# A change to a kernel

A Trainium2 kernel in raw Bass. Each change is traced through the code before it is run; then its result is given, and at the end why.

## The inputs

From the reference program:

~~~python
D_MODEL = 1024
BATCH = 1
SEQ = 4096
DEPTH = 1
CHUNK = 64
N_MIXERS = 4
HEAD_DIM = 64
W_MIX = D_MODEL
N_HEADS = W_MIX // HEAD_DIM
N_KV_HEADS = 4
KV_W = N_KV_HEADS * HEAD_DIM
SWA_WINDOW = 128
SWA_PREV_CHUNKS = SWA_WINDOW // CHUNK - 1
CHUNK_PREV = 8
REL_CLIP = 128
CONV_WIDTH = 3
N_MEM = 256
MEM_HEADS = 4
MEM_HEAD_DIM = 128
MEM_W = MEM_HEADS * MEM_HEAD_DIM
BRANCH_W = W_MIX + MEM_W
DECAY_LORA = 64
ICLR_LORA = 64
RWKV_HEADS = N_HEADS
RWKV_HEAD_DIM = HEAD_DIM
GN_EPS = 64e-5
NORM_EPS = 1e-6
NEG_INF = -1e30
P_A = 3 * W_MIX
P_B = W_MIX + 2 * KV_W
P_C = 3 * W_MIX
P_D = 3 * W_MIX + DECAY_LORA + ICLR_LORA
P_MIX = (P_A, P_B, P_C, P_D)
kernel_name = 'interleaved_chunk_causal_hybrid_trunk'
_drawn_inputs = setup_inputs
def setup_inputs(seed: int = 0) -> dict:
    key = jax.random.key(seed)
    ks = jax.random.split(key, 26)
    f32 = jnp.float32
    def nrm(k, shape, scale):
        return jax.random.normal(k, shape, f32) * scale
    n_a, n_b, n_c, n_d = _n_of(0), _n_of(1), _n_of(2), _n_of(3)
    extra = BRANCH_W + MEM_W
    return {
        'x': nrm(ks[0], (BATCH, SEQ, D_MODEL), 1.0),
        'mem': nrm(ks[1], (BATCH, N_MEM, D_MODEL), 1.0),
        'pre_norm': 1.0 + nrm(ks[2], (DEPTH, D_MODEL), 0.1),
        'post_norm': 1.0 + nrm(ks[3], (DEPTH, D_MODEL), 0.1),
        'mem_norm': 1.0 + nrm(ks[4], (DEPTH, D_MODEL), 0.1),
        'w_mem_kv': nrm(ks[5], (DEPTH, D_MODEL, 2 * MEM_W), D_MODEL ** -0.5),
        'w_out': nrm(ks[6], (DEPTH, BRANCH_W, D_MODEL), BRANCH_W ** -0.5),
        'w_in_a': nrm(ks[7], (n_a, D_MODEL, P_A + extra), D_MODEL ** -0.5),
        'conv_a': nrm(ks[8], (n_a, CONV_WIDTH, W_MIX), CONV_WIDTH ** -0.5),
        'w_in_b': nrm(ks[9], (n_b, D_MODEL, P_B + extra), D_MODEL ** -0.5),
        'sinks_b': nrm(ks[10], (n_b, N_HEADS), 1.0),
        'w_in_c': nrm(ks[11], (n_c, D_MODEL, P_C + extra), D_MODEL ** -0.5),
        'relbias_c': nrm(ks[12], (n_c, N_HEADS, 2 * REL_CLIP + 1), 0.5),
        'w_in_d': nrm(ks[13], (n_d, D_MODEL, P_D + extra), D_MODEL ** -0.5),
        'mu_d': jax.random.uniform(ks[14], (n_d, P_D), f32, 0.0, 1.0),
        'w0_d': jax.random.uniform(ks[15], (n_d, W_MIX), f32, -2.0, 4.0),
        'w2_d': nrm(ks[16], (n_d, DECAY_LORA, W_MIX), DECAY_LORA ** -0.5),
        'a0_d': nrm(ks[17], (n_d, W_MIX), 0.5),
        'a2_d': nrm(ks[18], (n_d, ICLR_LORA, W_MIX), ICLR_LORA ** -0.5),
        'kk_d': 0.85 + nrm(ks[19], (n_d, W_MIX), 0.1),
        'ka_d': 1.0 + nrm(ks[20], (n_d, W_MIX), 0.1),
        'rk_d': nrm(ks[21], (n_d, W_MIX), 0.1),
        'lnw_d': 1.0 + nrm(ks[22], (n_d, W_MIX), 0.1),
        'lnb_d': nrm(ks[23], (n_d, W_MIX), 0.02),
    }
def setup_inputs(seed=0):
    import zlib
    import numpy as np
    out = dict(_drawn_inputs(seed))
    spreads = {}
    factors = {'mem_norm': 7.083}
    for name, (base, spread) in spreads.items():
        noise = np.random.default_rng([zlib.crc32(name.encode()), seed]).standard_normal(out[name].shape)
        drawn = base * np.exp(spread * noise) if base else spread * noise
        out[name] = __import__('jax').numpy.asarray(drawn.astype(out[name].dtype))
    for name, factor in factors.items():
        out[name] = (out[name] * factor).astype(out[name].dtype)
    return out
~~~

## The kernel

This version passes the check below. Parts that the changes do not touch are left out, as marked.

~~~python
from contextlib import ExitStack
import concourse.bass as bass
from concourse import mybir
P = 128
D = 1024
SEQ = 4096
T = 512
NT = SEQ // T
SUB = T // P
KT = D // P
HK = KT // 2
CONV = 3
HALO = CONV - 1
MH = 4
HD = 128
NM = 256
# ... lines 17 to 19 left out
HALF = 512
EPS = 1e-6
SCALE = HD ** -0.5
MACROS = NT // 2
PAIRS = 20
PRODUCTS = 7
ALL_PAIRS = MACROS * PAIRS
# ... lines 27 to 30 left out
R1, R5, R6, R3, R7, R2, R4, M0, M1 = range(PRODUCTS + 2)
SLOTS = 4
CHUNKS = 6
UNIT = 2 * HALF
X_AFTER = {2: 0, 3: 2, 4: 1, 5: 3}
OUT = MACROS
OUT_PAIRS = NT * SUB // 2
LAST_PAIR = ALL_PAIRS + OUT_PAIRS - 1
FIRST_ORDER = [R1, R5, R6, R3, R7, R2, R4, M0, M1]
OUT_ORDER = [R1, R5, R6, R3, M0, R7, R2, M1, R4]
OUT_STEPS = [(ALL_PAIRS + j, r) for j in range(OUT_PAIRS) for r in (OUT_ORDER if j else FIRST_ORDER)]
# ... lines 42 to 50 stand in the diff
KV_UNIT = {}
for _p in range(ALL_PAIRS):
    for _r in range(PRODUCTS):
        UNIT_OF[_p, _r] = len(UNIT_OF) + len(KV_UNIT)
        _s = (_p - (MACROS - 1) * PAIRS) * PRODUCTS + _r
        if _s in KV_AT:
            for _h in range(2):
                KV_UNIT[KV_AT.index(_s), _h] = len(UNIT_OF) + len(KV_UNIT)
FIRST_OUT = len(UNIT_OF) + len(KV_UNIT)
for _p, _r in OUT_STEPS:
    UNIT_OF[_p, _r] = len(UNIT_OF) + len(KV_UNIT)
ALL_UNITS = len(UNIT_OF) + len(KV_UNIT)
# ... lines 63 to 90 left out
def trunk(nc, x, x_t, mem, in_gains, post_g, conv, w_in, w_kv, w_conv, w_mem, out):
# ... lines 92 to 96 left out
    with ExitStack() as ctx:
        base = -(-nc.sbuf_base // 64) * 64
        KB = 1024
        def at(name, offset, shape, dt=f32):
            return nc.alloc_sbuf_tensor_at(name, [P] + list(shape), dt, offset=base + offset)
        def sem(name):
            return ctx.enter_context(nc.semaphore(name))
# ... lines 104 to 111 left out
        M_AT = Z_AT + 4 * (HALO + T) * 4
        mix = at("mix", M_AT, [4, T])
# ... lines 114 to 118 left out
        Q_AT = U_AT + 8 * KB
        sqt = at("sqt", Q_AT, [2, T])
        acc = at("acc", Q_AT + 4 * KB, [T])
        first_sq = at("first_sq", 56 * KB, [2, KT, T])
        S_AT = Q_AT + 6 * KB
        st_w = at("st_w", S_AT, [2, HALF])
        C_AT = S_AT + 4 * KB
        ones = at("ones", C_AT, [P])
        ident = at("ident", C_AT + 512, [P])
        conv_w = at("conv_w", C_AT + 1024, [KT, CONV])
        z_halo = at("z_halo", C_AT + 1152, [KT, HALO])
        gains = at("gains", C_AT + 1216, [2, KT])
        eps = at("eps", C_AT + 1280, [1])
        rmax = at("rmax", C_AT + 1312, [SUB])
        nmax = at("nmax", C_AT + 1344, [SUB])
        rsum = at("rsum", C_AT + 1376, [SUB])
        rinv = at("rinv", C_AT + 1408, [SUB])
        ysq = at("ysq", C_AT + 1440, [2, 2])
# ... lines 137 to 142 stand in the diff
        raw_kv = [raws[:, 0:2, :], raws[:, 2:4, :]]
        v_t = at("v_t", Q_AT + 4 * KB, [NM])
        k_hi = at("k_hi", X_AT, [MH, NM], f32r)
        k_lo = at("k_lo", X_AT + 4 * KB, [MH, NM], f32r)
        probs = at("probs", X_AT + 8 * KB, [2, SUB, NM])
        pt_hi = at("pt_hi", X_AT + 16 * KB, [MT, T], f32r)
        pt_lo = at("pt_lo", X_AT + 20 * KB, [MT, T], f32r)
        v_hi = at("v_hi", X_AT + 24 * KB, [MT, MH * HD], f32r)
        v_lo = at("v_lo", X_AT + 28 * KB, [MT, MH * HD], f32r)
        q_hi = at("q_hi", 136 * KB, [T], f32r)
# ... lines 153 to 155 left out
        gated_mem = at("gated_mem", Q_AT, [2, T])
        x_r = at("x_r", X_AT, [2, KT, T], f32r)
        w_raw = at("w_raw", Z_AT, [MH, HALF])
        x_zb = at("x_zb", Z_AT, [2, D])
        x_st = at("x_st", U_AT + 6 * KB, [D])
        x_res = [x_zb[:, 0, :], x_zb[:, 1, :], x_st[:]]
        XP = len(x_res)
        post_gain = at("post_gain", Q_AT + 2 * KB, [D])
        psum = ctx.enter_context(nc.psum_tensor("banks", [P, 8, HALF], f32))
# ... lines 165 to 172 stand in the diff
        probs_t = psum[:, 6:8, :]
        mem_o = psum[:, 6, :]
        bank_m = [psum[:, 4, :], psum[:, 5, :]]
        junk = psum[:, 6:8, :]
        w_split = nc.dram_tensor("w_split", [UNITS0, P, UNIT], f32, kind="Internal").ap()
        mem_kept = nc.dram_tensor("mem_kept", [NT * SUB, P, MH, P], f32, kind="Internal").ap()
        q_kept = nc.dram_tensor("q_kept", [MACROS, MH, 2, P, T], f32, kind="Internal").ap()
        m_kept = nc.dram_tensor("m_kept", [MACROS, MH, 2, P, T], f32, kind="Internal").ap()
        g_kept = nc.dram_tensor("g_kept", [NT * SUB, 2, P, HK, P], f32, kind="Internal").ap()
        consts_set = sem("consts_set")
# ... lines 183 to 195 left out
        w_lo = sem("w_lo")
        unit_done = sem("unit_done")
        first_sq_done = sem("first_sq_done")
        first_added = sem("first_added")
        sq_done = sem("sq_done")
        acc_done = sem("acc_done")
# ... lines 202 to 207 stand in the diff
        hop_lo_done = sem("hop_lo_done")
        s1_done = sem("s1_done")
        p5_done = sem("p5_done")
        u2_done = sem("u2_done")
        c12_done = sem("c12_done")
        c22_done = sem("c22_done")
# ... lines 214 to 233 left out
        c22_full = sem("c22_full")
# ... lines 235 to 248 left out
        pv_done = sem("pv_done")
        mem_gated = sem("mem_gated")
        ysq_done = sem("ysq_done")
        ysd_done = sem("ysd_done")
        yrs_done = sem("yrs_done")
        y_scaled = sem("y_scaled")
# ... lines 255 to 260 stand in the diff
        Y_OF = [Y11, Y12, Y12, Y22, Y11, Y21, Y21]
        WM_HI = [x_r[:, 0, 0:HK, :], x_r[:, 1, 0:HK, :]]
        WM_LO = [x_r[:, 0, HK:, :], x_r[:, 1, HK:, :]]
# ... lines 264 to 269 stand in the diff
        def raw_landed(eng, p, x):
            eng.wait_ge(raw_dma[PLACE[p, x]], 16 * TIMES[p, x])
        def raw_used(eng, p, x):
            if x in (X11, X21):
                eng.wait_ge(w_sum, sums_before(p, R7))
            else:
                eng.wait_ge(w_lo, BUILT[UNIT_OF[p, {X12: R2, X22: R4, G0: M0, G1: M1}[x]]] + 1)
        def done_with(p, r):
            if kind_of(p) != "y":
                return UNIT_OF[p, r]
            if p == ALL_PAIRS:
                return UNIT_OF[p, {R3: M0, R7: R7, R2: M0, R4: M1}[r]]
            return UNIT_OF[p, {R3: M0, R7: R7, R2: R2, R4: R4}[r]]
        def mix_free(eng, p):
            if p == ALL_PAIRS:
                eng.wait_ge(g_kept_dma, 32 * 4 * MACROS)
            else:
                eng.wait_ge(y_final, 2 * (p - ALL_PAIRS))
# ... lines 288 to 291 left out
        TEMP = {R3: u2, R7: p5, R2: s1}
        OF = {R3: 1, R7: 3, R2: 0, R4: 2}
# ... lines 294 to 317 left out
                    eng.wait_ge(q_kept_dma, 16 * 2 * m)
            elif row_of(p) > FIRST_C:
                eng.wait_ge(tap0_done, 4 * conv_group(p))
                eng.wait_ge(halo_out, 2 * conv_group(p))
            elif m:
                eng.wait_ge(q_kept_dma, 16 * count("q", p))
# ... lines 324 to 330 stand in the diff
                if (p, x) in WAS:
                    raw_used(sp, *WAS[p, x])
                if p < PAIRS:
                    src = w_in[p, x]
                else:
                    sub = 2 * (p - ALL_PAIRS) + (x in (X21, X22, G1))
                    if x in (G0, G1):
                        for h in range(2):
                            sp.wait_ge(mem_kept_dma[h], 16 * MH // 2 * (sub // SUB + 1))
                        src = flat(mem_kept[sub])
                    else:
                        sp.wait_ge(g_kept_dma, 32 * 4 * (sub // (2 * SUB) + 1))
                        src = flat(g_kept[sub, 1 * (x in (X22, X12))])
                sp.dma_start(raw(p, x), src).then_inc(raw_dma[PLACE[p, x]], 16)
            def load_x(n, m):
                tile, half = n % 2, n // 2
                src = x_t[2 * m + tile] if m < MACROS else w_conv[tile]
                sp.dma_start(x_in[:, tile, half * HK:(half + 1) * HK, :],
                             src[:, half * HK:(half + 1) * HK, :]).then_inc(x_dma[n], 16)
            def load_unit(u, kept):
                slot = u % SLOTS
                sp.wait_ge(unit_done, u - SLOTS + 1)
                sp.dma_start(flat(slots[:, slot, :, :].bitcast(f32)), w_split[kept]).then_inc(slot_dma[slot], 16)
# ... lines 354 to 361 left out
            for u in range(UNITS0):
                p, r = divmod(u, PRODUCTS)
                slot = u % SLOTS
                sp.wait_ge(w_lo, u + 1)
                sp.dma_start(w_split[u], flat(slots[:, slot, :, :].bitcast(f32))).then_inc(slot_kept[slot], 16)
# ... lines 367 to 372 left out
                if r == R4 and p in X_AFTER:
                    sp.wait_ge(hop_lo_done, PRODUCTS)
                    load_x(X_AFTER[p], 1)
            for n in range(SLOTS):
                sp.wait_ge(slot_kept[n], 16 * len(range(n, UNITS0, SLOTS)))
# ... lines 378 to 387 left out
            def load_m(n):
                t, h = divmod(n, MH)
                if n >= 2:
                    sp.wait_ge(mem_gated, n - 1)
                else:
                    sp.wait_ge(w_lo, UNITS0 + 2 * KV_BLOCKS)
                sp.wait_ge(m_kept_dma, 16 * 2 * (t // 2 + 1))
                sp.dma_start(m_raw[n % 2], m_kept[t // 2, h, t % 2]).then_inc(m_dma[n % 2], 16)
            for m in range(1, MACROS):
                for i in range(PAIRS):
                    p = m * PAIRS + i
                    for r in range(PRODUCTS):
# ... lines 400 to 404 left out
                        if now == 2:
                            sp.wait_ge(hop_lo_done, (m + 1) * PRODUCTS)
                            sp.dma_start(mem_in[:], mem).then_inc(mem_dma, 16)
# ... lines 408 to 421 left out
                        if step in OUT_X_AT:
                            sp.wait_ge(pv_done, HEADS)
                            load_x(OUT_X_AT[step], OUT)
                        if step == OUT_RAW_AT:
                            sp.wait_ge(mem_gated, HEADS)
                            for x in (X11, X21, X22, X12, G0, G1):
                                load_raw(ALL_PAIRS, x)
                    if i in X_AFTER and m + 1 < MACROS:
                        sp.wait_ge(hop_lo_done, (m + 1) * PRODUCTS)
                        load_x(X_AFTER[i], m + 1)
            sp.wait_ge(tap0_done, 4 * 4 * MACROS)
            sp.wait_ge(halo_out, 2 * 4 * MACROS)
            sp.dma_start(w_raw[:], w_mem[0]).then_inc(w_mem_dma[0], 16)
            sp.wait_ge(hop_lo_done, OUT * PRODUCTS + R3 + 1)
            sp.dma_start(Y22, w_mem[1]).then_inc(w_mem_dma[1], 16)
# ... lines 437 to 442 stand in the diff
            pool.dma_start(conv_w[:], conv).then_inc(small_dma, 16)
            pool.memset(ones[:], 1.0).then_inc(consts_set, 1)
            pool.memset(eps[:], EPS).then_inc(consts_set, 1)
            pool.memset(z_halo[:], 0.0).then_inc(consts_set, 1)
            pool.memset(ident[:], 0.0).then_inc(consts_set, 1)
            pool.wait_ge(consts_set, 4)
            pool.affine_select(out=ident[:], in_=ident[:], compare_op=ALU.not_equal, fill=1.0, base=0,
                               pattern=[[-1, P]], channel_multiplier=1).then_inc(consts_set, 1)
            def kept_as(kept, m, f):
                return kept[m, 2 * f:2 * f + 2].rearrange("f t p n -> p (f t) n")
            def keep(p):
# ... lines 454 to 460 left out
                if kind == "m":
                    pool.wait_ge(silu_done, 4 * (count("mg", p) + 1))
                    pool.dma_start(kept_as(m_kept, m, i), mix[:]).then_inc(m_kept_dma, 16)
                if kind == "g":
                    group = (i - FIRST_C) // 4
                    pool.wait_ge(gated, 4 * (count("g", p) + 1))
                    for f in range(2):
                        pool.dma_start(g_kept[2 * SUB * m:2 * SUB * (m + 1), group // 2, :, group % 2 * 2 + f, :].rearrange("s p n -> p s n"),
                                       flat(mix[:, 2 * f:2 * f + 2, :]).rearrange("p (s n) -> p s n", n=P)).then_inc(g_kept_dma, 16)
            def keep_gated(n):
                t, h = divmod(n, MH)
                pool.wait_ge(mem_gated, n + 1)
                pool.dma_start(mem_kept[t * SUB:(t + 1) * SUB, :, h, :].rearrange("s p n -> p s n"),
                               gated_mem[:, n % 2, :].rearrange("p (s n) -> p s n", n=P)).then_inc(mem_kept_dma[n % 2], 16)
# ... lines 475 to 484 left out
            def load_residual(n):
                if n >= XP:
                    pool.wait_ge(out_dma[n % XP], 16 * (n // XP))
                pool.dma_start(x_res[n % XP], x[n * P:(n + 1) * P, :]).then_inc(x_res_dma[n % XP], 16)
            for h in range(2):
                pool.wait_ge(mem_kept_dma[h], 16 * HEADS // 2)
            pool.dma_start(post_gain[:], post_g).then_inc(post_dma, 16)
# ... lines 492 to 504 stand in the diff
                act.wait_ge(x_dma[tile + 2 * (k // HK)], 16)
                nc.scalar.activation(first_sq[:, tile, k:k + 2, :], x_in[:, tile, k:k + 2, :],
                                     ACT.Square).then_inc(first_sq_done, 1)
            def square(tile, k):
# ... lines 509 to 525 stand in the diff
                    act.wait_ge(unit_done, u - SLOTS + 1)
                    if u < UNITS0:
                        act.wait_ge(slot_kept[slot], 16 * (u // SLOTS))
                nc.scalar.activation(slots[:, slot, 0, :], src, ACT.Copy).then_inc(w_hi, 1)
            def unit_hi(p, r):
                if r in (R1, R2, R4, M0, M1):
                    raw_landed(act, p, {R1: X11, R2: X12, R4: X22, M0: G0, M1: G1}[r])
                else:
                    act.wait_ge(w_sum, sums_before(p, r))
                build_hi(UNIT_OF[p, r], unit_source(p, r))
# ... lines 536 to 546 left out
            def operand_hi(m, r):
                if m:
                    act.wait_ge(unit_done, UNIT_OF[m * PAIRS - 1, r] + 1)
                if m == OUT and r in (R1, R3, R2):
                    act.wait_ge(x_dma[{R1: 0, R3: 3, R2: 2}[r]], 16 * (OUT + 1))
                elif r == R1:
                    act.wait_ge(normed, normed_for(m, "11"))
                elif r == R5:
                    act.wait_ge(t_made, 4 * m + 1)
                elif r == R6:
                    act.wait_ge(t_made, 4 * m + 2)
                elif r == R3:
                    act.wait_ge(normed, normed_for(m, "22"))
                elif r == R2:
                    act.wait_ge(normed, normed_for(m, "21"))
                elif r == R7:
                    act.wait_ge(t_made, 4 * m + 3)
                elif r == R4:
                    act.wait_ge(t_made, 4 * m + 4)
                nc.scalar.activation(hop_hi[:, r, :, :], Y_OF[r], ACT.Copy).then_inc(hop_hi_done, 1)
            def evacuate(p, r):
                m, kind, a = p // PAIRS, kind_of(p), bank_a[p % 2]
                if r in (R1, R5, R6):
                    act.wait_ge(unit_done, UNIT_OF[p, r] + 1)
                if r == R4:
                    act.wait_ge(unit_done, done_with(p, R4) + 1)
# ... lines 573 to 590 left out
                if kind in "mg" and r in (R3, R7, R2, R4):
# ... lines 592 to 597 left out
                    if r == R4:
                        if kind == "g" and conv_group(p):
                            act.wait_ge(gated, 4 * conv_group(p))
                        dst, src = (st[:] if kind == "g" else mix[:, OF[r], :]), a
                    else:
                        act.wait_ge({R3: c12_done, R7: c22_done, R2: c11_done}[r], p + 1)
                        src = TEMP[r][:]
                        dst = src if kind == "g" else mix[:, OF[r], :]
                    nc.scalar.activation(dst, src, ACT.Silu).then_inc(silu_done, 1)
            def keys_values(b, part):
                act.wait_ge(unit_done, KV_UNIT[b, 1] + 1)
# ... lines 609 to 624 left out
            def soften(n):
# ... lines 626 to 628 left out
                for s in range(SUB):
                    nc.scalar.activation(probs[:, n % 2, s, :], scores[:, s, :], ACT.Exp, scale=SCALE, bias=nmax[:, s:s + 1],
                                         accum_out=rsum[:, s:s + 1]).then_inc(exp_done, 1)
# ... lines 632 to 636 left out
            def attention(step):
# ... lines 638 to 642 left out
                for n in range(HEADS):
                    if step == SCORE_AT[n] + 1:
                        if n + 1 < HEADS:
                            query(n + 1)
                        soften(n)
            def memory(p, r, step):
                if 6 <= step < 6 + KT // 2:
# ... lines 650 to 656 stand in the diff
                                act.wait_ge(acc_done, added_before(NT) + max(k - 2, 0))
# ... lines 658 to 664 stand in the diff
                    for half in range(2):
# ... lines 666 to 678 stand in the diff
                m, i = divmod(p, PAIRS)
                for r in range(PRODUCTS):
                    step = i * PRODUCTS + r
                    if m + 1 == MACROS:
                        if step - 1 in KV_AT:
                            keys_values(KV_AT.index(step - 1), 0)
                        if step - 2 in KV_AT and KV_AT.index(step - 2) >= MH:
                            keys_values(KV_AT.index(step - 2), 1)
# ... lines 687 to 709 left out
            def norm_root(n):
                p = ALL_PAIRS + n // 2
                if n == 0:
                    act.wait_ge(mem_gated, HEADS)
                if n % 2 == 0:
                    act.wait_ge(c12_done, p + 1)
                    act.wait_ge(c11_done, p + 1)
                else:
                    act.wait_ge(copied, count("qcy", p) + 1)
                    act.wait_ge(c22_full, p - ALL_PAIRS + 1)
                if n >= 2:
                    act.wait_ge(ysd_done, n - 1)
                nc.scalar.activation(flat(junk), flat(mix[:, n % 2 * 2:n % 2 * 2 + 2, :]), ACT.Square,
                                     accum_out=ysq[:, n % 2, 0:1]).then_inc(ysq_done, 1)
                act.wait_ge(ysq_done, n + 1)
                if n >= 2:
                    act.wait_ge(yrs_done, n - 1)
                nc.scalar.activation(ysd[:, n % 2:n % 2 + 1], ysq[:, n % 2, 0:1], ACT.Sqrt, scale=1.0 / D,
                                     bias=eps[:]).then_inc(ysd_done, 1)
            for n, (p, r) in enumerate(OUT_STEPS):
                if r == R1 and p > ALL_PAIRS:
                    norm_root(2 * (p - ALL_PAIRS) - 1)
                if r == M1:
# ... lines 733 to 739 stand in the diff
                    operand_hi(OUT, R4)
                if n == 2:
                    act.wait_ge(w_mem_dma[0], 16)
                    act.wait_ge(hop_lo_done, OUT * PRODUCTS + R7 + 1)
                    nc.scalar.activation(WM_HI[0], w_raw[:], ACT.Copy).then_inc(w_mem_hi, 1)
                if n == 3:
# ... lines 746 to 768 stand in the diff
                    if m < OUT:
                        dve.wait_ge(normed, normed_for(m, "12"))
                    else:
                        dve.wait_ge(x_dma[0], 16 * (OUT + 1))
                        dve.wait_ge(x_dma[1], 16 * (OUT + 1))
                    dst, a, b = Y12, Y12, Y11
                elif n == 1:
                    if m < OUT:
                        dve.wait_ge(normed, normed_for(m, "22"))
# ... lines 778 to 780 left out
                    dst, a, b = Y12, Y22, Y12
                elif n == 2:
                    dve.wait_ge(t_made, 4 * m + 2)
                    dst, a, b = Y11, Y12, Y11
                else:
                    dve.wait_ge(hop_lo_done, m * PRODUCTS + R2 + 1)
                    dst, a, b = Y21, Y21, Y12
                nc.vector.tensor_tensor(dst, a, b, ALU.subtract).then_inc(t_made, 1)
# ... lines 789 to 792 left out
            def weight_sum(p, r):
                if r == R5:
                    raw_landed(dve, p, X21)
                    raw_landed(dve, p, X22)
                    if p:
                        dve.wait_ge(w_lo, BUILT[UNIT_OF[PAIRS - 1 if p == ALL_PAIRS else p - 1, R3]] + 1)
# ... lines 799 to 803 left out
                elif r == R3:
                    raw_landed(dve, p, X12)
                    dve.wait_ge(w_lo, BUILT[UNIT_OF[p, R5]] + 1)
                    dve.wait_ge(w_sum, sums_before(p, R6))
                    args = st_w[:, 0, :], raw(p, X12), st_w[:, 1, :], ALU.subtract
                else:
                    dve.wait_ge(w_lo, BUILT[UNIT_OF[p, R6]] + 1)
# ... lines 811 to 840 left out
            def add(p, r):
                kind = kind_of(p)
                dve.wait_ge(unit_done, done_with(p, r) + 1)
                if r == R3:
                    dve.wait_ge(u2_done, p + 1)
                    src, done = bank_x, c12_done
                elif r == R7:
                    dve.wait_ge(p5_done, p + 1)
                    src, done = bank_a[p % 2], c22_done
                else:
                    dve.wait_ge(s1_done, p + 1)
                    src, done = bank_b, c11_done
                dst = TEMP[r][:]
                if kind in "qc":
                    if r == R3:
                        zb_free(dve, p)
                    dst = zb[:, OF[r], HALO:]
                if kind == "y":
                    if r in (R3, R7):
                        mix_free(dve, p)
                    dst = mix[:, OF[r], :]
                nc.vector.tensor_tensor(dst, src, TEMP[r][:], ALU.add).then_inc(done, 1)
            def use(p, r):
                kind, n, group = kind_of(p), OF[r], conv_group(p)
                if r != R4:
                    src = TEMP[r][:]
                elif kind == "g":
                    src = st[:]
                else:
                    dve.wait_ge(unit_done, UNIT_OF[p, R4] + 1)
                    src = bank_a[p % 2]
# ... lines 872 to 876 left out
                if kind == "u":
                    dst, done = zb[:, n, HALO:], z_done
                    if r == R4:
                        dve.wait_ge(copied, count("qcy", p))
                else:
                    dst, done = mix[:, n, :], (b_used if kind == "b" else gated)
# ... lines 883 to 885 left out
            def convolve(p, n):
# ... lines 887 to 907 left out
                dst = mix[:, n, :]
# ... lines 909 to 919 left out
            def row_maxima(n):
                dve.wait_ge(scores_done, n + 1)
                if n:
                    dve.wait_ge(exp_done, n * SUB)
                nc.vector.tensor_reduce(rmax[:], scores, AX.X, ALU.max).then_inc(rmax_done, 1)
                dve.wait_ge(rmax_done, n + 1)
                nc.vector.tensor_scalar(nmax[:], rmax[:], -SCALE, None, ALU.mult).then_inc(nmax_done, 1)
            def soften(n):
                dve.wait_ge(exp_done, (n + 1) * SUB)
                nc.vector.reciprocal(rinv[:], rsum[:]).then_inc(rinv_done, 1)
                dve.wait_ge(rinv_done, n + 1)
                for s in range(SUB):
                    row = probs[:, n % 2, s, :]
                    nc.vector.tensor_scalar(row, row, rinv[:, s:s + 1], None, ALU.mult).then_inc(probs_done, 1)
# ... lines 934 to 937 left out
            def gate(n):
# ... lines 939 to 942 left out
                nc.vector.tensor_tensor(gated_mem[:, n % 2, :], mem_o, m_raw[n % 2], ALU.mult).then_inc(mem_gated, 1)
            def attention(step):
# ... lines 945 to 956 left out
                for n in range(HEADS):
                    if step == SCORE_AT[n] + 2:
                        soften(n)
            def memory(p, r, step):
                if 7 <= step < 7 + KT // 2:
                    for k in (2 * (step - 7), 2 * (step - 7) + 1):
                        if k == 0:
                            continue
                        dve.wait_ge(sq_done, (NT - 2) * KT + k + 1)
                        if k > 1:
# ... lines 967 to 981 stand in the diff
                if step + 1 in KV_AT:
# ... lines 983 to 1000 stand in the diff
            for k in range(HK):
                norm(1, k)
            token_sum(0, 0)
            build(0, 1)
            for k in range(HK, KT):
# ... lines 1006 to 1070 left out
            def finish(n):
                one = slice(n % 2, n % 2 + 1)
                y, row = flat(mix[:, n % 2 * 2:n % 2 * 2 + 2, :]), x_res[n % XP]
                dve.wait_ge(ysd_done, n + 1)
                nc.vector.reciprocal(yrs[:, one], ysd[:, one]).then_inc(yrs_done, 1)
                dve.wait_ge(yrs_done, n + 1)
                if n == 0:
                    dve.wait_ge(post_dma, 16)
                nc.vector.scalar_tensor_tensor(out=y, in0=y, scalar=yrs[:, one], in1=post_gain[:],
                                               op0=ALU.mult, op1=ALU.mult).then_inc(y_scaled, 1)
                dve.wait_ge(x_res_dma[n % XP], 16 * (n // XP + 1))
                dve.wait_ge(y_scaled, n + 1)
                nc.vector.tensor_tensor(row, y, row, ALU.add).then_inc(y_final, 1)
            for n, (p, r) in enumerate(OUT_STEPS):
# ... lines 1085 to 1094 left out
                if r == M1:
                    dve.wait_ge(unit_done, UNIT_OF[p, M1] + 1)
                    dve.wait_ge(c22_done, p + 1)
                    nc.vector.tensor_tensor(mix[:, 3, :], bank_m[p % 2], mix[:, 3, :], ALU.add).then_inc(c22_full, 1)
# ... lines 1099 to 1101 left out
                if n == 1:
                    operand_lo(OUT, R4)
                ahead(OUT, n)
                if n in (3, 4):
                    half = n - 3
                    dve.wait_ge(w_mem_hi, half + 1)
# ... lines 1108 to 1114 stand in the diff
                (a, b), (c, d) = left, right
# ... lines 1116 to 1130 stand in the diff
                if u in BUILT:
                    pe.wait_ge(w_lo, BUILT[u] + 1)
                else:
                    pe.wait_ge(slot_dma[u % SLOTS], 16 * LOADS[u])
            def bank_read(p):
                kind = kind_of(p)
# ... lines 1137 to 1142 left out
            def multiply(p, r):
# ... lines 1144 to 1146 left out
                dst = {R5: bank_x, R3: bank_x, R2: bank_b}.get(r, bank_a[p % 2])
# ... lines 1148 to 1169 left out
                op.then_inc(unit_done, 1)
# ... lines 1171 to 1192 left out
            def score(n):
                h = n % MH
                pe.wait_ge(q_lo_done, n + 1)
                if n:
                    pe.wait_ge(exp_done, n * SUB)
                else:
                    pe.wait_ge(kv_lo_done, KV_BLOCKS)
# ... lines 1200 to 1203 left out
            def turn(n):
                pe.wait_ge(probs_done, (n + 1) * SUB)
# ... lines 1206 to 1218 left out
            def add_memory(p, r):
# ... lines 1220 to 1224 left out
                else:
                    outputs = [(1, bank_m[p % 2], True), (0, bank_a[p % 2], False)]
                    if first:
                        pe.wait_ge(exp_done, HEADS * SUB)
                    if p - ALL_PAIRS >= 2:
                        pe.wait_ge(c22_full, p - ALL_PAIRS - 1)
                for half, dst, start in outputs:
                    if r == M1 and half == 0:
                        pe.wait_ge(c22_done, p + 1)
                    if first and r == M0:
                        pe.wait_ge(w_mem_lo, half + 1)
                    for k in range(MH):
                        g = [a[:, k * P:(k + 1) * P] for a in unit(UNIT_OF[p, r])]
                        w = [a[:, k, :] for a in (WM_HI[half], WM_LO[half])]
                        op = product(dst, g, w, start and k == 0, k == MH - 1)
# ... lines 1240 to 1246 stand in the diff
                    step = i * PRODUCTS + r
                    multiply(p, r)
                    if m + 1 < MACROS:
# ... lines 1250 to 1258 stand in the diff
                            keys_values(KV_AT.index(step))
                        for n in range(HEADS):
                            if step == TURN_AT[n]:
                                turn(n)
                            if step == SCORE_AT[n]:
                                score(n)
                        for n in range(HEADS):
# ... lines 1266 to 1310 left out
~~~

## The check

Each version is built for the chip and then run in the instruction-level simulator with its race detector on. The run must end, and the outputs must be finite and agree with the reference within bounds. A version can fail by a data race, a semaphore race, a deadlock, NaN or inf, wrong values, a read of memory that it has not written, or a refusal by the build. The simulator fills memory that was never written with NaN and refuses most reads of bytes that still belong to an earlier tile.

## Change 1, to the kernel above

~~~diff
--- before.py
+++ after.py
@@ -42,9 +42,9 @@
 OUT_X_AT = {122: 0, 123: 1, 124: 3, 125: 2}
 OUT_RAW_AT = 127
 KV_BLOCKS = 2 * MH
-KV_AT = [17 + 2 * b for b in range(KV_BLOCKS)]
+KV_AT = [18 + 2 * b for b in range(KV_BLOCKS)]
 HEADS = NT * MH
-SCORE_AT = [33 + 80 * n // (HEADS - 1) for n in range(HEADS)]
+SCORE_AT = [34 + 79 * n // (HEADS - 1) for n in range(HEADS)]
 TURN_AT = [s + 3 for s in SCORE_AT]
 WEIGH_AT = [s + 4 for s in SCORE_AT]
 UNIT_OF = {}
@@ -137,6 +137,9 @@
         yms = at("yms", C_AT + 1472, [2])
         ysd = at("ysd", C_AT + 1504, [2])
         yrs = at("yrs", C_AT + 1536, [2])
+        tok_sd = at("tok_sd", C_AT + 1568, [2, SUB])
+        tok_rs = at("tok_rs", C_AT + 1600, [2, SUB])
+        y_bias = at("y_bias", C_AT + 1632, [1])
         mem_in = at("mem_in", X_AT, [KT, NM])
         mem_hi = at("mem_hi", X_AT + 8 * KB, [KT, NM], f32r)
         mem_lo = at("mem_lo", X_AT + 16 * KB, [KT, NM], f32r)
@@ -165,8 +168,7 @@
         bank_a = [psum[:, 0, :], psum[:, 1, :]]
         bank_x = psum[:, 2, :]
         bank_b = psum[:, 3, :]
-        token_sums = psum[:, 4, :]
-        first_sums = [psum[:, 4, :], psum[:, 5, :]]
+        spread_rs = [psum[:, 4, :], psum[:, 5, :]]
         kv_out = psum[:, 5, 0:NM]
         v_turned = psum[:, 6, 0:NM]
         scores = psum[:, 4:6, :].rearrange("p a (b m) -> p (a b) m", b=2)
@@ -202,6 +204,8 @@
         sums_done = sem("sums_done")
         sd_done = sem("sd_done")
         rs_done = sem("rs_done")
+        diag_done = sem("diag_done")
+        spread_done = sem("spread_done")
         normed = sem("normed")
         t_made = sem("t_made")
         hop_hi_done = sem("hop_hi_done")
@@ -255,6 +259,9 @@
         y_final = sem("y_final")
         x_res_dma = [sem(f"x_res_dma{n}") for n in range(XP)]
         out_dma = [sem(f"out_dma{n}") for n in range(XP)]
+        out_last = sem("out_last")
+        y_gained = sem("y_gained")
+        bias_done = sem("bias_done")
         block = ctx.enter_context(nc.Block())
         Y11, Y12 = x_in[:, 0, 0:HK, :], x_in[:, 1, 0:HK, :]
         Y21, Y22 = x_in[:, 0, HK:, :], x_in[:, 1, HK:, :]
@@ -264,6 +271,8 @@
         def flat(ap):
             return ap.rearrange("p a b -> p (a b)")
         def sums_of(tile):
+            return first_sq[:, tile, 0, :] if tile < 2 else acc[:]
+        def diag_of(tile):
             return st if tile == 1 else acc
         def raw(p, x):
             return raws[:, PLACE[p, x], :]
@@ -324,7 +333,7 @@
         def normed_for(m, block):
             return 2 * KT * m + (("11", "12", "22", "21") if m == 0 else ("11", "21", "12", "22")).index(block) * HK + HK
         def prefetch_steps(m):
-            return (45, 55, 58), (66, 76, 79)
+            return (45, 55, 59), (66, 76, 80)
         @block.sync
         def _(sp):
             def load_raw(p, x):
@@ -437,6 +446,12 @@
             for p in range(ALL_PAIRS + 1, LAST_PAIR + 1):
                 for x in (X11, X21, X22, X12, G0, G1):
                     load_raw(p, x)
+            n = NT * SUB - 1
+            for half in range(2):
+                part = slice(half * HALF, (half + 1) * HALF)
+                sp.wait_ge(y_final, n + half + 1)
+                sp.dma_start(out[n * P:(n + 1) * P, part], x_res[n % XP][:, part]).then_inc(out_last, 16)
+            sp.wait_ge(out_last, 32)
         @block.gpsimd
         def _(pool):
             pool.dma_start(gains[:], in_gains).then_inc(small_dma, 16)
@@ -492,13 +507,13 @@
             pool.wait_ge(w_mem_lo, 1)
             load_residual(0)
             load_residual(1)
-            for n in range(NT * SUB):
+            for n in range(NT * SUB - 1):
                 if n + 2 < NT * SUB:
                     load_residual(n + 2)
                 pool.wait_ge(y_final, n + 1)
                 pool.dma_start(out[n * P:(n + 1) * P, :], x_res[n % XP]).then_inc(out_dma[n % XP], 16)
             for n in range(XP):
-                pool.wait_ge(out_dma[n], 16 * len(range(n, NT * SUB, XP)))
+                pool.wait_ge(out_dma[n], 16 * len(range(n, NT * SUB - 1, XP)))
         @block.scalar
         def _(act):
             def first_squares(tile, k):
@@ -509,17 +524,18 @@
                 src = x_in[:, tile % 2, k, :]
                 act.wait_ge(x_dma[tile % 2 + 2 * (k // HK)], 16 * (tile // 2 + 1))
                 if k == 0:
-                    act.wait_ge(normed, tile * KT)
-                    nc.scalar.activation(sums_of(tile)[:], src, ACT.Square).then_inc(sq_done, 1)
+                    act.wait_ge(spread_done, tile)
+                    nc.scalar.activation(acc[:], src, ACT.Square).then_inc(sq_done, 1)
                 else:
                     if added_before(tile) + k > 2:
                         act.wait_ge(acc_done, added_before(tile) + k - 2)
                     nc.scalar.activation(sqt[:, k % 2, :], src, ACT.Square).then_inc(sq_done, 1)
             def root(tile, n=T):
                 act.wait_ge(sums_done, tile + 1)
-                sums = first_sums[tile] if tile < 2 else token_sums[:, 0:n]
-                nc.scalar.activation(sums_of(tile)[:, 0:n], sums, ACT.Sqrt, scale=1.0 / D,
-                                     bias=eps[:]).then_inc(sd_done, 1)
+                if tile >= 2:
+                    act.wait_ge(rs_done, tile - 1)
+                nc.scalar.activation(tok_sd[:, tile % 2, 0:n // P], spread_rs[tile % 2][:, 0:n // P], ACT.Sqrt,
+                                     scale=1.0 / D, bias=eps[:]).then_inc(sd_done, 1)
             def build_hi(u, src):
                 slot = u % SLOTS
                 if u >= SLOTS:
@@ -650,7 +666,7 @@
                     for k in (2 * (step - 6), 2 * (step - 6) + 1):
                         act.wait_ge(mem_dma, 16)
                         if k == 0:
-                            act.wait_ge(normed, NT * KT)
+                            act.wait_ge(spread_done, NT)
                             nc.scalar.activation(acc[:, 0:NM], mem_in[:, k, :], ACT.Square).then_inc(sq_done, 1)
                         else:
                             if k > 2 or added_before(NT):
@@ -658,7 +674,7 @@
                             nc.scalar.activation(sqt[:, k % 2, 0:NM], mem_in[:, k, :], ACT.Square).then_inc(sq_done, 1)
                 if step == 12:
                     root(NT, NM)
-                if step == 15:
+                if step == 17:
                     act.wait_ge(normed, NT * KT + KT)
                     nc.scalar.activation(mem_hi[:], mem_in[:], ACT.Copy).then_inc(mem_hi_done, 1)
                 if step + 1 in KV_AT:
@@ -666,13 +682,16 @@
                         kv_hi(KV_AT.index(step + 1), half)
             act.wait_ge(consts_set, 5)
             nc.scalar.activation(ysd[:, 0:1], eps[:], ACT.Sqrt)
-            for tile in range(2):
-                for k in range(0, KT, 2):
-                    first_squares(tile, k)
+            for k in range(0, KT, 2):
+                first_squares(0, k)
+            for k in range(0, HK, 2):
+                first_squares(1, k)
             root(0)
+            for k in range(HK, KT, 2):
+                first_squares(1, k)
             unit_hi(0, 0)
+            operand_hi(0, R1)
             root(1)
-            operand_hi(0, R1)
             unit_hi(0, 1)
             operand_hi(0, R5)
             for p in range(ALL_PAIRS):
@@ -733,7 +752,7 @@
                     norm_root(2 * (p - ALL_PAIRS))
                 if r in (R1, R5, R6):
                     evacuate(p, r)
-                if UNIT_OF[p, r] == done_with(p, R4):
+                if UNIT_OF[p, r] == done_with(p, R4) and p < LAST_PAIR:
                     evacuate(p, R4)
                 ahead(OUT, n)
                 if n == 1:
@@ -746,23 +765,37 @@
                     act.wait_ge(w_mem_dma[1], 16)
                     act.wait_ge(t_made, 4 * OUT + 4)
                     nc.scalar.activation(WM_HI[1], Y22, ACT.Copy).then_inc(w_mem_hi, 1)
-            norm_root(NT * SUB - 1)
+            act.wait_ge(c22_full, OUT_PAIRS)
+            act.wait_ge(ysd_done, NT * SUB - 2)
+            nc.scalar.activation(junk[:, 0, :], mix[:, 3, :], ACT.Square, accum_out=ysq[:, 1, 0:1]).then_inc(ysq_done, 1)
+            act.wait_ge(unit_done, ALL_UNITS)
+            nc.scalar.activation(junk[:, 1, :], bank_a[LAST_PAIR % 2], ACT.Square,
+                                 accum_out=ysq[:, 1, 1:2]).then_inc(ysq_done, 1)
+            act.wait_ge(ysq_done, NT * SUB + 1)
+            act.wait_ge(bias_done, 1)
+            act.wait_ge(yrs_done, NT * SUB - 2)
+            nc.scalar.activation(ysd[:, 1:2], ysq[:, 1, 1:2], ACT.Sqrt, scale=1.0 / D, bias=y_bias[:]).then_inc(ysd_done, 1)
         @block.vector
         def _(dve):
             def add_square(tile, k, n=T):
                 dve.wait_ge(sq_done, (tile - 2) * KT + k + 1)
                 if k > 1:
                     dve.wait_ge(acc_done, added_before(tile) + k - 1)
-                dst = sums_of(tile)[:, 0:n]
-                nc.vector.tensor_tensor(dst, sqt[:, k % 2, 0:n], dst, ALU.add).then_inc(acc_done, 1)
+                nc.vector.tensor_tensor(acc[:, 0:n], sqt[:, k % 2, 0:n], acc[:, 0:n], ALU.add).then_inc(acc_done, 1)
             def inverse(tile, n=T):
                 dve.wait_ge(sd_done, tile + 1)
-                dst = sums_of(tile)[:, 0:n]
-                nc.vector.reciprocal(dst, dst).then_inc(rs_done, 1)
+                if tile >= 2:
+                    dve.wait_ge(diag_done, SUB * (tile - 1))
+                rs = tok_rs[:, tile % 2, :]
+                nc.vector.reciprocal(rs[:, 0:n // P], tok_sd[:, tile % 2, 0:n // P]).then_inc(rs_done, 1)
+                dve.wait_ge(rs_done, tile + 1)
+                for c in range(n // P):
+                    nc.vector.tensor_scalar(diag_of(tile)[:, c * P:(c + 1) * P], ident[:], rs[:, c:c + 1], None,
+                                            ALU.mult).then_inc(diag_done, 1)
             def norm(tile, k):
-                dve.wait_ge(rs_done, tile + 1)
+                dve.wait_ge(spread_done, tile + 1)
                 row = x_in[:, tile % 2, k, :]
-                nc.vector.scalar_tensor_tensor(out=row, in0=row, scalar=gains[:, 0, k:k + 1], in1=sums_of(tile)[:],
+                nc.vector.scalar_tensor_tensor(out=row, in0=row, scalar=gains[:, 0, k:k + 1], in1=spread_rs[tile % 2],
                                                op0=ALU.mult, op1=ALU.mult).then_inc(normed, 1)
             def token_sum(m, n):
                 if n == 0:
@@ -967,15 +1000,15 @@
                             dve.wait_ge(acc_done, added_before(NT) + k - 1)
                         nc.vector.tensor_tensor(acc[:, 0:NM], sqt[:, k % 2, 0:NM], acc[:, 0:NM],
                                                 ALU.add).then_inc(acc_done, 1)
-                if step == 12:
+                if step == 13:
                     inverse(NT, NM)
-                if 13 <= step < 15:
-                    dve.wait_ge(rs_done, NT + 1)
-                    for k in range(HK * (step - 13), HK * (step - 13) + HK):
+                if 15 <= step < 17:
+                    dve.wait_ge(spread_done, NT + 1)
+                    for k in range(HK * (step - 15), HK * (step - 15) + HK):
                         row = mem_in[:, k, :]
-                        nc.vector.scalar_tensor_tensor(out=row, in0=row, scalar=gains[:, 1, k:k + 1], in1=acc[:, 0:NM],
+                        nc.vector.scalar_tensor_tensor(out=row, in0=row, scalar=gains[:, 1, k:k + 1], in1=spread_rs[NT % 2][:, 0:NM],
                                                        op0=ALU.mult, op1=ALU.mult).then_inc(normed, 1)
-                if step == 15:
+                if step == 17:
                     dve.wait_ge(mem_hi_done, 1)
                     nc.vector.tensor_tensor(mem_lo[:], mem_in[:], mem_hi[:].bitcast(f32),
                                             ALU.subtract).then_inc(mem_lo_done, 1)
@@ -983,18 +1016,25 @@
                     for half in range(2):
                         kv_lo(KV_AT.index(step + 1), half)
             dve.wait_ge(small_dma, 32)
-            for tile in range(2):
+            dve.wait_ge(consts_set, 5)
+            def add_first(tile, n):
                 sums = first_sq[:, tile, 0:2, :]
-                for n in range(1, HK):
+                if n < HK:
                     dve.wait_ge(first_sq_done, tile * HK + n + 1)
-                    if n > 1:
-                        dve.wait_ge(first_added, tile * HK + n - 1)
+                if n > 1:
+                    dve.wait_ge(first_added, tile * HK + n - 1)
+                if n < HK:
                     nc.vector.tensor_tensor(sums, sums, first_sq[:, tile, 2 * n:2 * n + 2, :], ALU.add).then_inc(first_added, 1)
-                dve.wait_ge(first_added, tile * HK + HK - 1)
-                nc.vector.tensor_tensor(sums[:, 0, :], sums[:, 0, :], sums[:, 1, :], ALU.add).then_inc(first_added, 1)
+                else:
+                    nc.vector.tensor_tensor(sums[:, 0, :], sums[:, 0, :], sums[:, 1, :], ALU.add).then_inc(first_added, 1)
+            for n in range(1, HK + 1):
+                add_first(0, n)
             inverse(0)
+            add_first(1, 1)
             for k in range(HK):
                 norm(0, k)
+            for n in range(2, HK + 1):
+                add_first(1, n)
             build(0, 0)
             inverse(1)
             operand_lo(0, R1)
@@ -1108,7 +1148,22 @@
                     dve.wait_ge(hop_lo_done, (OUT + 1) * PRODUCTS)
                     nc.vector.tensor_tensor(WM_LO[half], (w_raw[:], Y22)[half], WM_HI[half].bitcast(f32),
                                             ALU.subtract).then_inc(w_mem_lo, 1)
-            finish(NT * SUB - 1)
+            n, row = NT * SUB - 1, x_res[(NT * SUB - 1) % XP]
+            dve.wait_ge(c22_full, OUT_PAIRS)
+            dve.wait_ge(ysq_done, n + 1)
+            nc.vector.tensor_scalar(y_bias[:], ysq[:, 1, 0:1], 1.0 / D, EPS, ALU.mult, ALU.add).then_inc(bias_done, 1)
+            nc.vector.tensor_tensor(mix[:, 3, :], mix[:, 3, :], post_gain[:, HALF:], ALU.mult).then_inc(y_gained, 1)
+            dve.wait_ge(ysq_done, n + 2)
+            nc.vector.tensor_tensor(mix[:, 2, :], bank_a[LAST_PAIR % 2], post_gain[:, 0:HALF], ALU.mult).then_inc(y_gained, 1)
+            dve.wait_ge(ysd_done, n + 1)
+            nc.vector.reciprocal(yrs[:, 1:2], ysd[:, 1:2]).then_inc(yrs_done, 1)
+            dve.wait_ge(yrs_done, n + 1)
+            dve.wait_ge(x_res_dma[n % XP], 16 * (n // XP + 1))
+            for half in range(2):
+                part = row[:, half * HALF:(half + 1) * HALF]
+                dve.wait_ge(y_gained, 2)
+                nc.vector.scalar_tensor_tensor(out=part, in0=mix[:, 2 + half, :], scalar=yrs[:, 1:2], in1=part,
+                                               op0=ALU.mult, op1=ALU.add).then_inc(y_final, 1)
         @block.tensor
         def _(pe):
             def product(dst, left, right, first, last):
@@ -1116,15 +1171,22 @@
                 nc.tensor.matmul(dst, a, c, start=first, stop=False, skip_group_check=True)
                 nc.tensor.matmul(dst, a, d, start=False, stop=False, skip_group_check=True)
                 return nc.tensor.matmul(dst, b, c, start=False, stop=last, skip_group_check=True)
+            def sum_columns(tile, n=T):
+                for c in range(n // P):
+                    op = nc.tensor.matmul(spread_rs[tile % 2][:, c:c + 1], sums_of(tile)[:, c * P:(c + 1) * P], ones[:, 0:1],
+                                          start=True, stop=True)
+                op.then_inc(sums_done, 1)
             def sum_first(tile):
                 pe.wait_ge(first_added, (tile + 1) * HK)
-                nc.tensor.matmul(first_sums[tile], ones[:], first_sq[:, tile, 0, :], start=True,
-                                 stop=True).then_inc(sums_done, 1)
+                sum_columns(tile)
             def sum_tokens(tile, n=T):
                 pe.wait_ge(acc_done, added_before(tile + 1))
-                pe.wait_ge(sd_done, tile)
-                nc.tensor.matmul(token_sums[:, 0:n], ones[:], sums_of(tile)[:, 0:n], start=True,
-                                 stop=True).then_inc(sums_done, 1)
+                pe.wait_ge(normed, 2 * KT * (tile // 2))
+                sum_columns(tile, n)
+            def spread(tile, n=T):
+                pe.wait_ge(diag_done, SUB * tile + n // P)
+                nc.tensor.matmul(spread_rs[tile % 2][:, 0:n], ones[:], diag_of(tile)[:, 0:n], start=True,
+                                 stop=True).then_inc(spread_done, 1)
             def unit(u):
                 return slots[:, u % SLOTS, 0, :], slots[:, u % SLOTS, 1, :]
             def unit_ready(u):
@@ -1240,7 +1302,9 @@
                 op.then_inc(unit_done, 1)
             pe.wait_ge(consts_set, 5)
             sum_first(0)
+            spread(0)
             sum_first(1)
+            spread(1)
             for p in range(ALL_PAIRS):
                 m, i = divmod(p, PAIRS)
                 for r in range(PRODUCTS):
@@ -1250,9 +1314,13 @@
                         for half, (squares, sums, norms) in enumerate(prefetch_steps(m)):
                             if step == sums:
                                 sum_tokens(2 * (m + 1) + half)
+                            if step == norms - 1:
+                                spread(2 * (m + 1) + half)
                     else:
                         if step == 11:
                             sum_tokens(NT, NM)
+                        if step == 14:
+                            spread(NT, NM)
                         if step - 1 in KV_AT and KV_AT.index(step - 1) >= MH:
                             turn_values(KV_AT.index(step - 1))
                         if step in KV_AT:
~~~

### Trace

1. Hunks in order.
- Constants: `KV_AT` becomes 18..32, `SCORE_AT` starts at 34.
- New SBUF `tok_sd`, `tok_rs`, `y_bias` at C_AT+1568, +1600, +1632.
- `spread_rs` names banks 4 and 5; `token_sums` and `first_sums` go.
- New semaphores `diag_done`, `spread_done`, `out_last`, `y_gained`, `bias_done`.
- `sums_of` is now `first_sq[:, tile, 0, :]` or `acc`; `diag_of` is `st` or `acc`.
- Prefetch norms move to 59 and 80.
- Sync stores row block 31 in halves; gpsimd stores 31 blocks.
- Scalar: `square`, `root`, memory steps, start order, last R4 evacuation, tail.
- Vector: `inverse` builds diagonals, `norm` reads PSUM, start order, memory steps, tail.
- Tensor: `sum_columns`, `spread`, and their call sites.

2. Arithmetic. `sum_columns` puts `sums[:, c*P:(c+1)*P]` stationary and `ones[:, 0:1]` moving, so output partition i of column c is the sum over p of `sums[p, c*128+i]`. The diagonal is `ident[p,j]*rs[p,c]`; `ones.T @ diag` gives `rs[j,c]` on every partition at column c*128+j. That is the row the norm needs. Four `start=True` matmuls share one bank: the Trainium skill's PSUM page says the flag clears bits and leaves data, and nothing here accumulates, so columns 0..2 survive.

3. Space. `raw_kv` takes `raws` chunks 0..3 and `q_hi` lies at 136 KB, consistent with 2 KB chunks from 128 KB, six ending at 140 KB, and X_AT = 140 KB, Z_AT = 172 KB. This base is inferred from partly omitted lines. Then 176128 + 8224 (z) + 8192 (mix) + 8192 (U) + 6144 (Q) + 4096 (S) = 210976 = C_AT, and y_bias ends at +1636: 212612. About 212,800 bytes are usable, leaving about 200. The growth from the old end is 92 bytes. No overrun follows, though omitted lines keep the total from being exact.

4. Start, does the new interleaving deadlock? Scalar issues four squares of tile 0, two of tile 1 (`first_sq_done` = 6), then `root(0)`. Vector's `add_first(0,1..4)` waits 2, 3, 4 and `first_added` 1, 2, 3, giving `first_added` = 4. Tensor `sum_first(0)` needs 4, so `sums_done` = 1 and `root(0)` runs. `inverse(0)` needs `sd_done` 1 and gives `diag_done` = 4, which `spread(0)` needs. `add_first(1,1)` waits 6, already issued before `root(0)`. `norm(0,0..3)` waits `spread_done` 1. `add_first(1,2)` waits 7, issued after `root(0)`. `operand_hi(0, R1)` waits `normed` 4, available. `build(0,0)` follows `unit_hi(0,0)`; `root(1)` needs `sums_done` 2 from `first_added` 8, all issued before `build`. No cycle.

5. Does `operand_hi(0, R1)`, now before `root(1)`, overwrite sums still to be read? It writes 8 KB. `first_sq` starts at 56 KB, exactly the size of one seven-operand array; even if `hop_hi` lay there, R1 would cover 56..64 KB, tile 0's first squares, whose sum was read before `sums_done` 1. Tile 1 begins at 72 KB. `operand_lo(0,R1)` still follows `inverse(1)`, hence both sums. It closes.

6. Constants before first read: vector now has `dve.wait_ge(consts_set, 5)` ahead of `ident`; tensor has the same for `ones`. Scalar waits 5 before `eps`.

7. `acc` over tiles. Tile 0's diagonal uses `acc`, tile 1's `st`. `square(2,0)` waits `spread_done` 2, so both reads are over. For tile 3 it waits 3; `spread(2)` is at step 58, squares at 66. Within tile 2, the diagonal overwrites `acc` only after `sd_done` 3, which follows `sums_done` 3; only the last column matmul increments, and the skill's TensorE page says MATMULs complete in program order. `st` is next written by a scalar Silu behind `unit_done`, after `spread(1)` on the tensor queue.

8. `tok_sd` and `tok_rs` reuse: `root(2)` waits `rs_done` 1, the reciprocal of tile 0; `inverse(2)` waits `diag_done` 4, the last read of tile 0's `tok_rs`. For tile 8 these are 7 and 28. The same-engine read of `tok_rs` as scalar is guarded by `rs_done, tile + 1`.

9. Bank collisions. `sum_tokens(tile)` waits `normed` 16*(tile//2): 16 for tiles 2 and 3, 48 for 6 and 7, 64 for tile 8. Each covers every norm reading the same-parity bank in the previous macro. The root that last read the same bank, which the dropped `sd_done` wait also covered, is implied, since a norm needs spread, diagonal and root. `spread` overwrites columns 0..3 after `diag_done`, hence after the root read. `norm` has one PSUM tensor input, which is legal. In the last macro `kv_out` (bank 5) starts at 18, after the wait for 64; `scores` (4, 5) waits `kv_lo_done`, behind the memory norms.

10. Prefetch steps: tensor sums at 55, spread at 58, norm from 59. The placement of `root` and `inverse` is left out. Printed waits form root, inverse, spread, norm; an inverse at 58 would still need only sums at 55. No cycle is shown.

11. Memory: sum 11, root 12, inverse 13, spread 14 (waits 32+2 = 34), norms 15 and 16, mem_hi and mem_lo 17, first KV 18. `normed` reaches 72 at 16, as scalar step 17 asks. Scalar step 6 waits `spread_done` 8, already issued in macro 2. For the second KV unit at step 18 the slot wait reaches only step 16. KV ends at 32, scores start at 34, the old gap of two; the last score stays 113, so turns and weighing still precede 122.

12. Tail counts. `norm_root` covers n = 0..30: `ysq_done` 31, `ysd_done` 31. The mix-3 square gives `ysq_done` 32, the bank square 33. Vector waits 32 for `y_bias` and the in-place gain on `mix[:, 3, :]`, so scalar's read is complete. It waits 33 before reading bank 1 (pair 95), so the two readers of that bank do not overlap; `unit_done ALL_UNITS` closes the tensor writes, R4 being the last unit.
Scalar's final Sqrt waits 33, `bias_done` 1 and `yrs_done` 30, the previous reader of `ysd[:, 1]`. The value is s2/D + s1/D + EPS, correct.

13. With the last R4 evacuation skipped, who writes `mix[:, 2, :]`? The gain multiply does, from `bank_a[1]`, with columns 0..511. Row block 29 was there; vector's own R7 add waited `mix_free` = `y_final` 30. The old `copied` wait went with the removed `norm_root(31)`; any other consumer of that last increment is not printed.

14. Output. `y_final` is 31 after block 30, then 32 and 33; sync waits 32 and 33. Block 31 uses `x_res[1]`, with `x_res_dma` 16*11; its loads 1, 4, ..., 31 number 11, and the last is issued at loop n = 29. Gpsimd's closing counts are 11, 10, 10 for blocks 0..30. `out_last` waits 32 for both DMAs in full.

15. No fault was found. The riskiest new access is the vector norm reading banks 4 and 5 while tensor later reuses them; `pe.wait_ge(normed, 2 * KT * (tile // 2))` closes it. Residual doubt lies in the omitted step placement and the tight space total. The forecast is a pass.

Verdict before the run: it passes the check (chance of passing: 86 in 100).

### Result

The version passed the check. It also gave the right result on a Trainium2 chip.

## Why change 1 passed

A near version failed with a data race:

~~~text
PsumBankConflict: PSUM bank conflict (core 0): Activation READ(banks) and the earlier DVE READ(banks) both use PSUM bank 1, partitions 0-31, and nothing orders them: the earlier instruction is DVE instruction #1882 and engine Activation is only synchronized with DVE instructions through #1876.
Prior Instruction I-10051 : DVE TensorTensor wait:S[unit_done]>=720 out=[dt.float32@mix_55_set+1024:[[2048, 128], [1, 512]]] in=[dt.float32@banks_set+512:[[4096, 128], [1, 512]], dt.float32@post_gain_99_set:[[1024, 128], [1, 512]]] op=AluOpType.mult  update:S[y_gained]++1
[cut]
~~~

From that version to this one:

~~~diff
--- before.py
+++ after.py
@@ -1154,5 +1154,5 @@
             nc.vector.tensor_scalar(y_bias[:], ysq[:, 1, 0:1], 1.0 / D, EPS, ALU.mult, ALU.add).then_inc(bias_done, 1)
             nc.vector.tensor_tensor(mix[:, 3, :], mix[:, 3, :], post_gain[:, HALF:], ALU.mult).then_inc(y_gained, 1)
-            dve.wait_ge(unit_done, ALL_UNITS)
+            dve.wait_ge(ysq_done, n + 2)
             nc.vector.tensor_tensor(mix[:, 2, :], bank_a[LAST_PAIR % 2], post_gain[:, 0:HALF], ALU.mult).then_inc(y_gained, 1)
             dve.wait_ge(ysd_done, n + 1)
~~~

The change could most easily have broken in its tail. `LAST_PAIR` is 95, so scalar's last Square and vector's gain multiply both read `bank_a[1]`, PSUM bank 1. For the data in that bank each operation needs only finished matmuls, but the two readers are different engines on one bank.

`dve.wait_ge(ysq_done, n + 2)` orders them. `n` is 31, so it waits for 33. `norm_root` for 0 to 30 gives 31 increments, the Square of `mix[:, 3, :]` gives the 32nd, and the Square of bank 1 gives the 33rd. Vector therefore starts reading after scalar's read has completed.

The near version had `dve.wait_ge(unit_done, ALL_UNITS)` there. `ALL_UNITS` is 560 + 16 + 144 = 720, the `wait:S[unit_done]>=720` printed on I-10051. Scalar's Square waits for the same count, so both were released together. The message names vector's multiply and an Activation read of bank 1; its second instruction is cut, but only that Square fits: vector's multiply comes after `dve.wait_ge(ysq_done, n + 1)`, which follows every earlier scalar read of the bank, and scalar's last Sqrt reads no PSUM.

The deciding rule comes from the message and agrees with the Trainium skill's PSUM page: two engines must not touch one bank and quadrant at once, two reads included. The page reports `PSUM_COLLISION` and mostly wrong data for this pairing; the near version on a chip is not run.

The trace in hindsight. The forecast was right. Step 12 decided it: it counted `ysq_done` to 33 and concluded that the two readers of bank 1 "do not overlap", the very pair at fault in the near version. Step 15 ranked the norm's reads of banks 4 and 5 as riskiest and did not list this pair.

Step 3 inferred its base from left-out lines, step 5 supposed the place of `hop_hi`, and step 10 worked without the lines that place `root` and `inverse`. The passing run settles those doubts as far as the check goes, together with step 13's doubt about another consumer of the dropped `copied` increment; the separate chip run gave the right result.

To carry over. When a change makes two engines read one PSUM bank and quadrant directly, check that one engine's read is ordered after the completion of the other's read, directly or through other waits, as here by a wait on the semaphore that the other's read increments; a shared wait on the matmul that filled the bank releases both at once.
